# A change to a kernel

A Trainium2 kernel in Tile. Each change is traced through the code before it is run; then its result is given, and at the end why.

## The inputs

From the reference program:

~~~python
D_MODEL = 1024
BATCH = 1
SEQ = 256
DEPTH = 2
HEAD_DIM = 64
EPS = 1e-6
SWA_Q_HEADS = 8
SWA_KV_HEADS = 2
SWA_GROUP = SWA_Q_HEADS // SWA_KV_HEADS
WINDOW = 128
BLOCK = 128
SWA_WIDTH = SWA_Q_HEADS * HEAD_DIM
KV_WIDTH = SWA_KV_HEADS * HEAD_DIM
SSM_WIDTH = D_MODEL // 2
SSM_GROUP_CH = 16
SSM_GROUPS = SSM_WIDTH // SSM_GROUP_CH
SSM_STATE = 64
DT_MIN = 0.001
DT_MAX = 0.1
EVEN_IN = SWA_WIDTH + 2 * KV_WIDTH + SSM_WIDTH
EVEN_MIX = SWA_WIDTH + SSM_WIDTH
SB_HEADS = D_MODEL // HEAD_DIM
SB_WIDTH = SB_HEADS * HEAD_DIM
SB_BLOCK = 128
D_FF = -(-8 * D_MODEL // (3 * 256)) * 256
N_EVEN = (DEPTH + 1) // 2
N_ODD = DEPTH // 2
DEPTH_2 = 1
GLA_HEADS = 4
GLA_DK = 64
GLA_DV = 128
GLA_LOWRANK = 16
GLA_TAU = 16.0
GLA_CHUNK = 64
MOBA_HEADS = 8
MOBA_DH = 64
MOBA_BLOCK = 256
MOBA_TOPK = 3
MOBA_QCHUNK = 128
REL_BUCKETS = 32
REL_MAX_DIST = 128
MEM_LEN = 256
MEM_HEADS = 4
MEM_DH = 128
N_GROUPS = 4
EXPERTS_PER_GROUP = 8
N_EXPERTS = N_GROUPS * EXPERTS_PER_GROUP
def setup_inputs(seed=0):
    out = dict(first_inputs(seed))
    for name, value in second_inputs(seed + 1).items():
        if name != "x":
            out[name + "_2"] = value
    return out
def setup_inputs(seed=0):
    import zlib
    import numpy as np
    out = dict(_drawn_inputs(seed))
    spreads = {}
    factors = {'even_norm': 3.682,
     'q_norm': 5.761,
     'k_norm': 8.0,
     'sinks': 4.31,
     'ssm_a_re': 56.502,
     'ssm_c_im': 2.692,
     'ssm_b_glu': 8.0,
     'odd_norm': 2.729,
     'g_mem_2': 8.0,
     'g_mix_2': 3.109,
     'b_alpha_2': 3.601,
     'g_gla_head_2': 3.69,
     'g_cross_2': 8.0,
     'b_router_group_2': 28.896,
     'b_router_expert_2': 57.288,
     'g_final_2': 8.057,
     'g_moe_2': 8.0,
     'w_router_group_2': 2.77,
     'w_router_expert_2': 2.835}
    for name, (base, spread) in spreads.items():
        noise = np.random.default_rng([zlib.crc32(name.encode()), seed]).standard_normal(out[name].shape)
        drawn = base * np.exp(spread * noise) if base else spread * noise
        out[name] = __import__('jax').numpy.asarray(drawn.astype(out[name].dtype))
    for name, factor in factors.items():
        out[name] = (out[name] * factor).astype(out[name].dtype)
    return out
~~~

## The kernel

This version passes the check below. Parts that the changes do not touch are left out, as marked.

~~~python
import math
from contextlib import ExitStack
import numpy as np
import concourse.bass as bass
import concourse.tile as tile
from concourse import mybir
F32 = mybir.dt.float32
F32R = mybir.dt.float32r
BF16 = mybir.dt.bfloat16
I32 = mybir.dt.int32
AF = mybir.ActivationFunctionType
OP = mybir.AluOpType
AX = mybir.AxisListType
PSUM = bass.MemoryType.PSUM
P = 128
S = 256
D = 1024
EPS = 1e-6
NEG = -1e30
DFF = 2816
CAP = 64
# ... lines 22 to 37 left out
class K:
    def __init__(self, tc, a, out, stop=None):
        self.tc, self.nc, self.a, self.out, self.stop = tc, tc.nc, a, out, stop
        self.ctx = ExitStack()
        self.tg = 0
    def pool(self, name, bufs=1, ctx=None, **kw):
        if kw.get("space") != bass.MemoryType.DRAM:
            kw["reuse_waits"] = "tile"
        return (ctx or self.ctx).enter_context(self.tc.tile_pool(name=name, bufs=bufs, **kw))
# ... lines 47 to 52 left out
    def ps(self, name="ps"):
        return self.psum.tile([P, 512], F32, tag="ps", name=name)
# ... lines 55 to 59 left out
    def mm(self, out, lhsT, rhs, start, stop, **kw):
        self.lastmm = self.nc.tensor.matmul(out, lhsT, rhs, start=start, stop=stop, **kw).ins
# ... lines 62 to 66 left out
    def load(self, src):
        n1, n2 = src.shape[1], src.shape[2]
        w = self.wtile(n1, n2)
        self.nc.sync.dma_start(w, src)
        return w
    def wtile(self, n1, n2):
        self.nw += 1
        return self.wrot[self.nw % len(self.wrot)]().rearrange("p (a b) -> p a b", a=n1)
    def grow(self, name, nw, nh, nt, ctx=None):
        ctx = ctx or self.ctx
        keep = self.wrot, self.hrot, self.trot
# ... lines 78 to 85 left out
            self.hrot, self.nh = [lambda: pool.tile([P, 2048], F32R, tag="wh", name="wh")] * nh + self.hrot, -1
# ... lines 87 to 89 left out
        ctx = ExitStack()
        keep = self.wrot, self.hrot, self.nw, self.nh
# ... lines 92 to 94 left out
        self.wrot, self.hrot, self.nw, self.nh = self.wbase, self.hbase, -1, -1
# ... lines 96 to 126 left out
    def put_split(self, h, l, src, eng=None):
        return (self.nc.scalar.activation(h, src, AF.Copy).ins,
                (eng or self.nc.vector).tensor_tensor(l, src, h.bitcast(F32), op=OP.subtract).ins)
    def rsqrt(self, y, v, scale, pool, v2=None):
        V = self.nc.vector
# ... lines 132 to 140 left out
        V.tensor_scalar(yi, x.bitcast(I32), 1, None, op0=OP.arith_shift_right)
        V.tensor_scalar(xh, x, -0.5, None, op0=OP.mult)
        V.tensor_scalar(yi, yi, -1, 0x5F3759DF, op0=OP.mult, op1=OP.add)
        for _ in range(3):
# ... lines 145 to 151 left out
        return bass.AP(tensor=src.tensor, offset=src.offset, ap=[[0, P], [1, n]])
    def gain(self, src, q=None):
        g = self.gpool.tile([P, D], F32, tag="gain", name="gain")
        (q or self.nc.gpsimd).dma_start(g, self.bcast_row(src, D))
        return g
    def inv_rms(self, xt):
        ss = self.small.tile([P, 2], F32, tag="ss", name="ss")
        for c in range(2):
            junk = self.junkp.tile([P, 512], BF16, tag="junk", name="junk")
            self.nc.scalar.activation(junk, xt[:, c * 512:(c + 1) * 512], AF.Square, scale=1.0 / 32,
                                      accum_out=ss[:, c:c + 1])
        r = self.small.tile([P, 1], F32, tag="rstd", name="rstd")
        self.rsqrt(r, ss[:, 0:1], None, self.small, ss[:, 1:2])
        return r
    def xT_pair(self, name):
        return (self.xpool.tile([P, 8, S], F32R, tag="xTh", name=name + "h"),
                self.xpool.tile([P, 8, S], F32R, tag="xTl", name=name + "l"))
# ... lines 169 to 173 left out
    def gemm_ts(self, ps, halves, xp, cs=(0, 1)):
# ... lines 175 to 186 left out
    def ffn(self, x, i):
        nc, a = self.nc, self.a
        V = nc.vector
        wg, wu, wd = a["ffn_w_gate"][i], a["ffn_w_up"][i], a["ffn_w_down"][i]
# ... lines 191 to 196 left out
        nrm = self.norm = Norm(self, x, a["ffn_norm"][i], "fx")
        xp = nrm.xp
        yield
        with ExitStack() as ctx:
            acc = self.accs(ctx)
# ... lines 202 to 206 left out
            for j in range(n):
# ... lines 208 to 227 left out
                if 0 < j < n - 1:
                    piece = down(j - 1)
                    for t in range(2):
                        self.accumulate(acc, [piece], t, j == 1, False)
            self.nh = -1
            late = [down(n - 2), down(n - 1)]
            self.finish(x, acc, late, False)
    def ktiles(self, m):
        return [(m[0][:, k], m[1][:, k]) for k in range(m[0].shape[1])]
    def residual(self, x, acc, t, c):
        xs = x[:, t, c * 512:(c + 1) * 512]
        self.nc.vector.tensor_tensor(xs, xs, acc[t][c], op=OP.add)
    def accumulate(self, acc, pieces, t, first, last, cs=(0, 1)):
        ts = slice(t * P, (t + 1) * P)
        k = [(lhs[f], wp[f]) for lhs, wp in pieces for f in range(len(lhs))]
        for c in cs:
            cols = slice(c * 512, (c + 1) * 512)
            for i, ((lh, ll), (wh, wl)) in enumerate(k):
                self.mm3(acc[t][c], (lh[:, ts], ll[:, ts]), (wh[:, 0, cols], wl[:, 0, cols]),
                         first and i == 0, last and i == len(k) - 1)
    def out_proj(self, x, pieces, mp, skew=1, hooks=(), acc=None):
        ctx = ExitStack()
        acc = acc or self.accs(ctx)
        n = len(mp) // 2
        late = []
        for j in range(n):
# ... lines 254 to 256 left out
            if j < n - 1 - skew:
                for t in range(2):
                    self.accumulate(acc, [piece], t, j == 0, False)
            else:
                late.append(piece)
        self.finish(x, acc, late, len(late) == n)
        ctx.close()
    def finish(self, x, acc, late, first):
        self.norm = None
        self.pre_next()
        def done(t, c):
# ... lines 268 to 273 stand in the diff
        done(0, 0)
        done(0, 1)
        done(1, 0)
        self.accumulate(acc, late, 1, first, True, (1,))
        done(1, 1)
    def even(self, x):
        nc, a = self.nc, self.a
        ctx = ExitStack()
# ... lines 282 to 292 left out
        g = self.gain(a["even_norm"][0], nc.scalar)
# ... lines 294 to 297 left out
        for i in range(8):
            self.mm(warm[:, 0:P], self.ones, self.ones, True, True)
# ... lines 300 to 302 left out
        tu.append(self.load_cols(w, 1024))
        s5.load_rest()
        nrm = Norm(self, x, None, "ex", g=g)
        nrm.keep(s5.work().rearrange("p (t n) -> p t n", t=2))
        xp = nrm.xp
        for t in range(2):
            for c in range(2):
                nrm.part(t, c)
# ... lines 311 to 321 left out
        after = self.last[0]
# ... lines 323 to 333 left out
        for j in range(3):
# ... lines 335 to 344 left out
            pv = pq[j].rearrange("p (t h d) -> p t h d", t=2, d=64)
# ... lines 346 to 399 left out
        keep = self.hrot
        self.xgbuf = s5.work
# ... lines 402 to 423 left out
        ss = pool.tile([P, 2, 10], F32, tag="qss", name="qss")
        for t in range(2):
            for h in range(10):
                junk = self.junkp.tile([P, 512], BF16, tag="junk", name="junk")
# ... lines 428 to 461 left out
        self.last = self.put_split(mix[:, 0, :, ts], mix[:, 1, :, ts], o.rearrange("p (k n) -> p k n", k=4))
# ... lines 463 to 470 left out
        src = []
# ... lines 472 to 514 left out
        V = nc.vector
# ... lines 516 to 518 left out
        nrm = self.norm = Norm(self, x, a["odd_norm"][0], "ox")
        xp = nrm.xp
        yield
        ctx = ExitStack()
# ... lines 523 to 589 left out
                      acc=[[self.ps("acc") for _ in range(2)] for _ in range(2)])
        pctx.close()
        ctx.close()
    def stick(self, pp, q, k, v, mix, i):
        nc = self.nc
        V = nc.vector
# ... lines 596 to 603 left out
        nc.scalar.activation(e, e, AF.Exp, scale=-1.0)
        nc.scalar.activation(e, e, AF.Ln, bias=1.0)
        V.scalar_tensor_tensor(sp, zv, 0.0, e, op0=OP.max, op1=OP.add)
# ... lines 607 to 618 left out
        ps = z[:, 0]
        for par in range(2):
            pr = slice(64 * par, 64 * par + 64)
            hs = slice((2 * i + par) * 64, (2 * i + par) * 64 + 64)
# ... lines 623 to 625 left out
    def bias_table(self, tp, ctx):
        nc = self.nc
        bias = tp.tile([P, 8, 256], F32, name="bias")
        oh = self.b8("oh")
        val, oh = oh[0:8, 512:1024], oh[0:33, 0:512]
# ... lines 631 to 636 left out
        ps = self.pa("bt")
# ... lines 638 to 642 left out
        nc.gpsimd.dma_start(bias, bass.AP(tensor=dv.tensor, offset=dv.offset, ap=[[1, P], [512, 8], [1, 256]]))
        return bias
    def mixer(self, x):
        nc, a = self.nc, self.a
        V, G = nc.vector, nc.gpsimd
# ... lines 648 to 650 left out
        nrm = self.norm = Norm(self, x, a["g_mix_2"][0], "mx")
        xp = nrm.xp
        yield
        ctx = ExitStack()
        self.grow("m", 0, 0, 4, ctx)
        mp = self.pool("mix", 1, ctx)
# ... lines 657 to 671 left out
        pr = [self.ps("r") for _ in range(2)]
        for c in range(2):
            for j in range(2):
                self.gemm_ts(pr[j], w0[j], xp, (c,))
                if c + j == 0:
                    nrm.part(1, 1)
        r, R = nrm.both()
        Rb = R[:, None].to_broadcast([P, 2, S])
        for j in range(2):
            for t in range(2):
                nc.scalar.activation(rg[:, t, j * 256:(j + 1) * 256], pr[j][:, t * 256:(t + 1) * 256], AF.Silu,
                                     scale=r[:, t:t + 1])
        self.seg = mp.tile([P, 512], F32, name="seg")
        nc.gpsimd.memset(self.seg, 1.0)
        nc.gpsimd.memset(self.seg.rearrange("p (m c) -> p m c", c=64)[:, :, 0:1], 0.0)
        self.causal64 = mp.tile([P, 64], F32, name="causal64")
        nc.gpsimd.memset(self.causal64, 1.0)
        for g in range(2):
# ... lines 690 to 695 stand in the diff
        G.dma_start(bal, a["b_alpha_2"][0].rearrange("(f p) -> p f", p=P))
        wlr = mp.tile([P, 8, 16], F32)
        G.dma_start(wlr, w[:, 1536:1552].rearrange("(k p) n -> p k n", p=P))
        ggl = mp.tile([P, 512], F32)
        G.dma_start(ggl, bass.AP(tensor=a["g_gla_head_2"].tensor, offset=a["g_gla_head_2"].offset,
# ... lines 701 to 703 left out
        for j in range(2):
            ps = self.ps("gv")
            ts(ps, 512 + j * 256)
            for t in range(2):
                nc.scalar.activation(vg[:, t, j * 256:(j + 1) * 256], ps[:, t * 256:(t + 1) * 256], AF.Copy,
                                     scale=r[:, t:t + 1])
        for t in range(2):
            G.tensor_tensor(rg[:, t], rg[:, t], ggl, op=OP.mult)
        memn = self.mem_norm()
        next(memn)
        ps = self.ps("alr")
# ... lines 715 to 719 left out
        ps = self.ps("la")
# ... lines 721 to 724 left out
        for f in range(2):
            fs = slice(f * S, (f + 1) * S)
# ... lines 727 to 730 left out
        nc.scalar.activation(d1, d1, AF.Ln, bias=1.0)
        V.scalar_tensor_tensor(la, la, 0.0, d1, op0=OP.min, op1=OP.subtract)
        V.tensor_tensor_scan(cum, self.seg, la, 0.0, op0=OP.mult, op1=OP.add)
# ... lines 734 to 741 left out
        nc.scalar.activation(e2, d1, AF.Exp, scale=-1.0 / 16)
        nc.scalar.activation(e1, d1, AF.Exp, scale=1.0 / 16)
        nc.scalar.activation(e3, d2, AF.Exp, scale=-1.0 / 16)
        nc.scalar.activation(e4, cum, AF.Exp, scale=1.0 / 16)
        qb = self.b8("gqk").rearrange("p (i n) -> p i n", i=4)
        q, qs, ks, kl = [qb[:, i] for i in range(4)]
        V.scalar_tensor_tensor(two(q), two(psk[0]), 0.125, Rb, op0=OP.mult, op1=OP.mult)
        V.tensor_tensor(two(kr), two(psk[1]), Rb, op=OP.mult)
        V.tensor_tensor(ks, kr, e2, op=OP.mult)
        V.tensor_tensor(qs, q, e1, op=OP.mult)
        V.tensor_tensor(kl, kr, e3, op=OP.mult)
        V.tensor_tensor(q, q, e4, op=OP.mult)
        og = mp.tile([P, 2, 4, S], F32R, name="og")
        gla = self.gla(mp, q, qs, ks, kl, vg, rg, e4, og)
        bias = self.bias_table(op, octx)
# ... lines 757 to 808 left out
        keep = self.hrot
# ... lines 810 to 824 left out
        ps = self.pa("mo")
# ... lines 826 to 834 left out
        V = nc.vector
# ... lines 836 to 851 left out
        ps = self.pa("klT")
# ... lines 853 to 879 left out
        os_, sq = o[:, 0], o[:, 1]
# ... lines 881 to 900 left out
        ss = mp.tile([P, 8], F32, name="gss")
# ... lines 902 to 943 left out
    def mem(self, x):
        nc, a = self.nc, self.a
        V = nc.vector
# ... lines 947 to 951 left out
        nrm = self.norm = Norm(self, x, a["g_cross_2"][0], "cx")
        xp = nrm.xp
        yield
        self.nw = 0
        lq.append(self.load_cols(wq, 256))
        lv = [self.load_cols(wkv, 512 + j * 256) for j in range(2)]
        ctx = ExitStack()
        self.grow("ch", 0, 4, 0, ctx)
        mp = self.pool("mem", 1, ctx)
# ... lines 961 to 966 left out
        for j in range(2):
# ... lines 968 to 972 left out
            V.tensor_tensor(k[:, 2 * j:2 * j + 2], ps.rearrange("p (t n) -> p t n", t=2),
                            Rm[:, None].to_broadcast([P, 2, S]), op=OP.mult)
        wp = [[self.split(w[:, :, f * P:(f + 1) * P]) for f in range(2)] for w in lq]
        for j in range(2):
# ... lines 977 to 979 left out
            if j == 0:
                r, R = nrm.both()
            V.tensor_tensor(qT[:, 2 * j:2 * j + 2], ps.rearrange("p (t n) -> p t n", t=2),
                            R[:, None].to_broadcast([P, 2, S]), op=OP.mult)
        bp = self.b8_of(self.pool("memb", 2, ctx))
        att = [self.cross(mp, bp(), t, qT, k, v, om) for t in range(2)]
        for j in range(2):
# ... lines 987 to 991 left out
            for t in range(2):
                nc.scalar.activation(v[:, t, j * 256:(j + 1) * 256], ps[:, t * 256:(t + 1) * 256], AF.Copy,
                                     scale=rm[:, t:t + 1])
# ... lines 995 to 1001 left out
    def cross(self, pool, b, t, qT, k, v, om):
        ts = slice(t * P, (t + 1) * P)
# ... lines 1004 to 1007 left out
        pT = self.transpose_p(pool, b[:, 1024:], att, den, 4, S)
        yield
        ps = self.pa("co")
        for i, h in enumerate(self.parity(4)):
# ... lines 1012 to 1069 stand in the diff
        nc, a = self.nc, self.a
# ... lines 1071 to 1141 stand in the diff
            for t in range(2):
                for i in range(2):
                    e = 2 * p + i
                    V.tensor_scalar(ow[:, t, i * CAP:(i + 1) * CAP], io, rk[:, t, e:e + 1], Wt[:, t, e:e + 1],
                                    op0=OP.is_equal, op1=OP.mult)
            ps = self.ps("owT")
            for t in range(2):
                nc.tensor.transpose(ps[:, t * P:(t + 1) * P], ow[:, t], self.ident)
# ... lines 1150 to 1161 stand in the diff
                for c in range(2):
                    ch = [self.load(w[2 * p + i, c * 512:(c + 1) * 512, :].rearrange("(k p) n -> p k n", p=P))
                          for i in range(2)]
                    for k in range(4):
                        for i in range(2):
                            self.mm(ps[64 * i:64 * i + 64, :], xe[:, 4 * c + k, 64 * i:64 * i + 64],
# ... lines 1168 to 1217 stand in the diff
        V.tensor_copy(mi, mx)
        most = nc.values_load(mi, min_val=0, max_val=S)
        wg, wu, wd = (a[n][0] for n in ("w_exp_gate_2", "w_exp_up_2", "w_exp_down_2"))
        with tc.If(most > CAP):
# ... lines 1222 to 1228 stand in the diff
                for t in range(2):
                    for c in range(2):
# ... lines 1231 to 1251 stand in the diff
                                nc.scalar.activation(hT[:, f], hT[:, f], AF.Silu)
# ... lines 1253 to 1280 stand in the diff
    def consts(self):
        nc = self.nc
        cp = self.cpool
        self.ones = cp.tile([P, P], F32, name="ones")
        nc.vector.memset(self.ones, 1.0)
        self.ident = cp.tile([P, P], F32, name="ident")
        nc.gpsimd.memset(self.ident, 1.0)
        nc.gpsimd.affine_select(out=self.ident, in_=self.ident, pattern=[[-1, P]], compare_op=OP.is_equal,
                                fill=0.0, base=0, channel_multiplier=1)
# ... lines 1290 to 1296 stand in the diff
        a = self.a
# ... lines 1298 to 1303 stand in the diff
    def run(self):
        nc, a = self.nc, self.a
        self.cpool = self.pool("const")
        self.small = self.pool("small", 2)
        self.gpool = self.pool("gain", 1)
        self.junkp = self.pool("junk", 1)
        self.xpool = self.pool("xT", 1)
        self.nw = self.nh = self.nt = 0
        self.hold, self.low = [], None
        self.wrot, self.hrot, self.trot = [], [], []
        self.grow("a", 3, 4, 0)
        self.wbase, self.hbase, self.hbpool = self.wrot, self.hrot, self.hpool
        self.psum = self.pool("psum", 4, space=PSUM)
        x = self.cpool.tile([P, 2, D], F32, name="x")
        self.consts()
        self.nrm = self.pool("nrm", 1, side="right")
# ... lines 1320 to 1322 left out
        names = [name for name, _ in stages]
        stages = stages[:names.index(self.stop)] if self.stop in names else stages
        self.nexts = [s for _, s in stages]
# ... lines 1326 to 1330 left out
        self.trot = [self.b8_of(self.pool(f"bt{i}", 1, side="right")) for i in range(2)]
        self.xgbuf = self.trot[0]
        for _, stage in stages:
            if stage in self.nexts:
                self.pre_next()
            for _ in stage:
                pass
        if self.stop:
            if self.stop == "mem":
                self.memctx.close()
            for t in range(2):
                nc.sync.dma_start(self.out[0, t * P:(t + 1) * P, :], x[:, t])
        self.ctx.close()
# ... lines 1344 to 1362 stand in the diff
            k.nc.scalar.activation(self.xp[0][sl], pv, AF.Copy)
        else:
            ins = k.put_split(self.xp[0][sl], self.xp[1][sl], pv)
            if self.pool is k.nrm:
                k.hold = list(ins)
    def keep(self, xg):
        self.xg, self.kept = xg, True
    def rms(self):
        k, nc, pool = self.k, self.k.nc, self.pool
        V = nc.vector
        ss = pool.tile([P, 2, 2], F32, tag="nss", name="nss")
        for t in range(2):
            for c in range(2):
                junk = k.junkp.tile([P, 512], BF16, tag="junk", name="junk")
                nc.scalar.activation(junk, self.x[:, t, c * 512:(c + 1) * 512], AF.Square, scale=1.0 / 32,
                                     accum_out=ss[:, t, c:c + 1])
        V.tensor_tensor(ss[:, :, 0], ss[:, :, 0], ss[:, :, 1], op=OP.add)
# ... lines 1380 to 1385 stand in the diff
        dg = pool.tile([P, 2, P], F32, tag="ndg", name="ndg")
        V.tensor_tensor(dg, k.ident[:, None].to_broadcast([P, 2, P]), r[:, :, None].to_broadcast([P, 2, P]),
                        op=OP.mult)
        ps = k.ps("R")
        k.mm(ps[:, 0:S], k.ones, dg.rearrange("p t n -> p (t n)"), True, True)
        R = pool.tile([P, S], F32, tag="nR", name="nR")
        nc.scalar.activation(R, ps[:, 0:S], AF.Copy)
        return R
    def both(self):
        r = self.rms()
        return r, self.spread(r)
class S5:
# ... lines 1398 to 1409 left out
    def zeros(self):
        k, G = self.k, self.nc.gpsimd
        self.T = self.fp.tile([P, 2, 16, 64], F32, name="T")
        self.Q = self.fp.tile([P, 2, 16, 5, 32], F32, name="Q")
        G.memset(self.Q.rearrange("p c s k q -> p (c s k q)"), 0.0)
# ... lines 1415 to 1417 left out
    def load_b(self):
        nc, a = self.nc, self.k.a
        self.bn = self.r0[:, 1024:1536].rearrange("p (c s q) -> p c s q", c=2, s=16)
        for c, n in enumerate(("ssm_b_re", "ssm_b_im")):
            nc.sync.dma_start(self.bn[:, c], bass.AP(tensor=a[n].tensor, offset=a[n].offset,
# ... lines 1423 to 1439 left out
    def cmul(self, out, f, y, n):
        V = self.nc.vector
        t1 = self.tp.tile([P, n, 16], F32, tag="cm1", name="cm1")
        t2 = self.tp.tile([P, n, 16], F32, tag="cm2", name="cm2")
# ... lines 1444 to 1452 left out
        V = nc.vector
# ... lines 1454 to 1456 left out
        ps = k.pa("s5p")
# ... lines 1458 to 1464 left out
        V.tensor_tensor(th, ai, dt, op=OP.mult)
        V.tensor_tensor(adt, ar, dt, op=OP.mult)
# ... lines 1467 to 1485 left out
        den, t1, t2, t3 = sm("den"), cx("t1", 2), cx("t2", 2), cx("t3")
# ... lines 1487 to 1494 left out
        V.tensor_tensor(t1, t1, t2, op=OP.add)
# ... lines 1496 to 1504 left out
        V.tensor_tensor(self.mag4, mag, mag, op=OP.mult)
        V.tensor_tensor(self.mag4, self.mag4, self.mag4, op=OP.mult)
# ... lines 1507 to 1514 left out
        V, G = nc.vector, nc.gpsimd
# ... lines 1516 to 1548 left out
        V = nc.vector
# ... lines 1550 to 1562 left out
        self.D0 = k.gpool.tile([P, D], F32, tag="gain", name="D0").rearrange("p (s a) -> p s a", s=16)
# ... lines 1564 to 1567 left out
        self.cd = cd = sp.tile([P, 2, 16, 16], F32, name="cd")
# ... lines 1569 to 1578 left out
        ps = k.pa("s5d")
# ... lines 1580 to 1584 left out
        G = nc.gpsimd
        self.KT = k.xpool.tile([P, 16, 4, 32], F32, tag="xTh", name="KT")
        self.clear = G.memset(self.KT.rearrange("p s b q -> p (s b q)"), 0.0).ins
        self.ub = self.work()
        Q, cd, d2 = self.Q, self.cd, self.d2
# ... lines 1590 to 1636 left out
        self.pv, self.H = {}, {}
    def states_in(self, j):
        pv = self.k.ps("v").rearrange("p (c t a) -> p c t a", c=2, t=4)
# ... lines 1640 to 1642 left out
        self.pv[j] = pv
    def step(self, j):
        nc, k = self.nc, self.k
        V = nc.vector
# ... lines 1647 to 1649 left out
        A, Gs, H = w8[:, 0:2], w8[:, 2], w8[:, 3]
        rot = self.T[:, :, None, 4 * j:4 * j + 4].rearrange("p i c t a -> p i c (t a)").to_broadcast([P, 2, 2, 256])
        pv = self.pv[j].rearrange("p c t a -> p c (t a)")
# ... lines 1653 to 1676 left out
        V = nc.vector
# ... lines 1678 to 1730 left out
~~~

## The check

Each version is built for the chip and then run in the instruction-level simulator with its race detector on. The run must end, and the outputs must be finite and agree with the reference within bounds. A version can fail by a data race, a semaphore race, a deadlock, NaN or inf, wrong values, a read of memory that it has not written, or a refusal by the build. The simulator fills memory that was never written with NaN and refuses most reads of bytes that still belong to an earlier tile. Tile gives a tile its slot at its first write; tiles of one tag take their slots in the order in which the code first writes them, while other ready work may be reordered; a deadlock over slots is found when the kernel is built.

## Change 1, to the kernel above

~~~diff
--- before.py
+++ after.py
@@ -268,6 +268,8 @@
             self.residual(x, acc, t, c)
             if self.norm and (t, c) != (1, 1):
                 self.norm.part(t, c)
+                if self.norm.fast:
+                    self.norm.rms_part(t, c)
         for i, piece in enumerate(late):
             self.accumulate(acc, [piece], 0, first and i == 0, i == len(late) - 1)
         self.accumulate(acc, late, 1, first, True, (0,))
@@ -690,6 +692,7 @@
             pr = slice(64 * g, 64 * g + 64)
             nc.gpsimd.affine_select(out=self.causal64[pr], in_=self.causal64[pr], pattern=[[1, 64]],
                                     compare_op=OP.is_ge, fill=0.0, base=0, channel_multiplier=-1)
+        G.tensor_tensor(self.wr, self.wr, self.gcol[:, :, None].to_broadcast([P, 8, 36]), op=OP.mult)
         wau = mp.tile([16, 256], F32)
         G.dma_start(wau, a["w_alpha_up_2"][0])
         bal = mp.tile([P, 2], F32)
@@ -1012,58 +1015,55 @@
             for b in range(2):
                 self.mm(ps[:, h * P:(h + 1) * P], v[:, b, h * P:(h + 1) * P], pT[:, b, i], b == 0, b == 1)
         self.put_split(om[:, 0, :, ts], om[:, 1, :, ts], ps.rearrange("p (k n) -> p k n", k=4))
-    def first_of(self, pool, ge, seg, n):
+    def first_of(self, pool, ge, seg, n, name):
         V = self.nc.vector
         c = pool.tile([P, 2, n], F32, name="fo_c", tag=f"fo_c{n}")
-        o = pool.tile([P, 2, n], F32, name="fo_o", tag=f"fo_o{n}")
+        o = pool.tile([P, 2, n], F32, name=name)
         V.tensor_tensor_scan(c.rearrange("p t n -> p (t n)"), seg[:, 0:2 * n], ge.rearrange("p t n -> p (t n)"), 0.0,
                              op0=OP.mult, op1=OP.add)
         V.scalar_tensor_tensor(o, c, 1.0, ge, op0=OP.is_equal, op1=OP.mult)
         return o
-    def route(self, pool, lg, seg4, seg32):
+    def route(self, pool, lg, seg4, seg8):
         nc = self.nc
         V = nc.vector
         gl, el = lg[:, :, 0:4], lg[:, :, 4:36]
         def t2(name, *n):
             return pool.tile([P, 2, *n], F32, name=name)
+        def groups(m):
+            return m.rearrange("p t (g e) -> p t g e", g=4)
         def over(m, n):
-            return m[:, :, None].to_broadcast([P, 2, n])
-        gm, ngm, eg, gs = t2("gm"), t2("ngm"), t2("eg", 4), t2("gs")
+            return m[..., None].to_broadcast(list(m.shape) + [n])
+        m1, m2, gm = t2("m1", 4), t2("m2", 4), t2("gm")
+        e32, ge, em = t2("e32", 32), t2("ge", 4), t2("em", 32)
+        V.tensor_reduce(m1, groups(el), axis=AX.X, op=OP.max)
         V.tensor_reduce(gm, gl, axis=AX.X, op=OP.max)
-        ge = t2("ge", 4)
+        V.tensor_tensor(groups(e32), groups(el), over(m1, 8), op=OP.is_ge)
         V.tensor_tensor(ge, gl, over(gm, 4), op=OP.is_ge)
-        og = self.first_of(pool, ge, seg4, 4)
-        pen = t2("pen", 4)
-        V.tensor_scalar(pen, og, 1.0, -NEG, op0=OP.subtract, op1=OP.mult)
-        em = t2("em", 32)
-        V.tensor_tensor(em.rearrange("p t (g e) -> p t g e", g=4), el.rearrange("p t (g e) -> p t g e", g=4),
-                        pen[:, :, :, None].to_broadcast([P, 2, 4, 8]), op=OP.add)
-        m1, m2, e32 = t2("m1"), t2("m2"), t2("e32", 32)
-        V.tensor_reduce(m1, em, axis=AX.X, op=OP.max)
-        V.tensor_tensor(e32, em, over(m1, 32), op=OP.is_ge)
-        o1 = self.first_of(pool, e32, seg32, 32)
-        A, Wt = t2("A", 32), t2("Wt", 32)
-        V.scalar_tensor_tensor(em, o1, 2.0 * NEG, em, op0=OP.mult, op1=OP.add)
-        V.tensor_copy(A, o1)
-        V.tensor_reduce(m2, em, axis=AX.X, op=OP.max)
-        V.tensor_tensor(e32, em, over(m2, 32), op=OP.is_ge)
-        o2 = self.first_of(pool, e32, seg32, 32)
-        V.tensor_tensor(A, A, o2, op=OP.add)
+        o1 = self.first_of(pool, e32, seg8, 32, "o1")
+        og = self.first_of(pool, ge, seg4, 4, "og")
+        V.scalar_tensor_tensor(em, o1, 2.0 * NEG, el, op0=OP.mult, op1=OP.add)
+        V.tensor_reduce(m2, groups(em), axis=AX.X, op=OP.max)
+        V.tensor_tensor(groups(o1), groups(o1), over(og, 8), op=OP.mult)
+        V.tensor_tensor(groups(e32), groups(em), over(m2, 8), op=OP.is_ge)
+        o2 = self.first_of(pool, e32, seg8, 32, "o2")
+        V.tensor_tensor(groups(o2), groups(o2), over(og, 8), op=OP.mult)
+        A, Wt = pool.tile([P, 2, 32], BF16, name="A"), t2("Wt", 32)
+        V.tensor_tensor(A, o1, o2, op=OP.add)
         yield A
+        ngm, eg, gs = t2("ngm"), t2("eg", 4), t2("gs")
         V.tensor_scalar(ngm, gm, -1.0, None, op0=OP.mult)
         for t in range(2):
             nc.scalar.activation(eg[:, t], gl[:, t], AF.Exp, bias=ngm[:, t:t + 1], accum_out=gs[:, t:t + 1])
         V.reciprocal(gs, gs)
-        p2, d, w2 = t2("p2"), t2("d"), t2("w2")
+        p2, d = t2("p2", 4), t2("d", 4)
         V.tensor_tensor(p2, m2, m1, op=OP.subtract)
         nc.scalar.activation(p2, p2, AF.Exp)
         V.tensor_scalar(d, p2, 1.0, None, op0=OP.add)
         V.reciprocal(d, d)
-        V.tensor_tensor(d, d, gs, op=OP.mult)
-        V.tensor_tensor(w2, d, p2, op=OP.mult)
-        V.tensor_tensor(Wt, A, o2, op=OP.subtract)
-        V.tensor_tensor(Wt, Wt, over(d, 32), op=OP.mult)
-        V.tensor_tensor(o2, o2, over(w2, 32), op=OP.mult)
+        V.tensor_tensor(d, d, over(gs, 4), op=OP.mult)
+        V.tensor_tensor(p2, d, p2, op=OP.mult)
+        V.tensor_tensor(groups(Wt), groups(o1), over(d, 8), op=OP.mult)
+        V.tensor_tensor(groups(o2), groups(o2), over(p2, 8), op=OP.mult)
         V.tensor_tensor(Wt, Wt, o2, op=OP.add)
         yield Wt
     def moe(self, x):
@@ -1071,71 +1071,67 @@
         V = nc.vector
         wg, wu, wd = (a[n][0] for n in ("w_exp_gate_2", "w_exp_up_2", "w_exp_down_2"))
         xT = self.xpool.tile([P, 8, S], F32, tag="xTh", name="rT")
-        nrm = self.norm = Norm(self, x, a["g_moe_2"][0], None, [xT])
-        xg = self.trot[-1]().rearrange("p (t n) -> p t n", t=2)
-        nrm.keep(xg)
+        nrm = self.norm = Norm(self, x, None, None, [xT])
+        nrm.fast = True
         wr, br = self.wr, self.br
         yield
         ctx = ExitStack()
-        nw = 9
+        nw = 11
         wpool = self.pool("moew", nw, ctx)
-        rp = self.pool("moer", 2, ctx)
         mp = self.pool("moe", 1, ctx)
         b, hb = self.wbase[0], self.hbpool
-        self.wrot = ([lambda: self.xpool.tile([P, 2048], F32, tag="xTl", name="w")] + [b] * 3
-                     + [lambda: hb.tile([P, 2048], F32, tag="wh", name="w")] * 4
-                     + [lambda: wpool.tile([P, 2048], F32, tag="w", name="w")] * nw
-                     + [self.trot[0], lambda: self.xpool.tile([P, 2048], F32, tag="xTh", name="w")])
+        mw = [lambda: wpool.tile([P, 2048], F32, tag="w", name="w")] * nw
+        self.wrot = (self.trot + mw[:1] + [lambda: self.xpool.tile([P, 2048], F32, tag="xTl", name="w")] + [b] * 3
+                     + [lambda: hb.tile([P, 2048], F32, tag="wh", name="w")] * 4 + mw[1:]
+                     + [lambda: self.xpool.tile([P, 2048], F32, tag="xTh", name="w")])
         self.nw = -1
         io = mp.tile([P, CAP], F32)
-        nc.gpsimd.iota(io, pattern=[[1, CAP]], base=0, channel_multiplier=0, allow_small_or_imprecise_dtypes=True)
-        seg4 = mp.tile([P, 2, 4], F32)
-        seg32 = mp.tile([P, 2, 32], F32)
-        for q in (seg4, seg32):
+        nc.gpsimd.iota(io, pattern=[[1, CAP]], base=1, channel_multiplier=0, allow_small_or_imprecise_dtypes=True)
+        seg4 = mp.tile([P, 8], F32)
+        seg8 = mp.tile([P, 64], F32)
+        for q, n in ((seg4, 4), (seg8, 8)):
             nc.gpsimd.memset(q, 1.0)
-            nc.gpsimd.memset(q[:, :, 0:1], 0.0)
-        seg4, seg32 = [q.rearrange("p t n -> p (t n)") for q in (seg4, seg32)]
+            nc.gpsimd.memset(q.rearrange("p (m n) -> p m n", n=n)[:, :, 0:1], 0.0)
         lg = mp.tile([P, 2, 36], F32, name="lg")
         pl = [self.ps("rt") for _ in range(2)]
         for t in range(2):
             if t:
                 nrm.part(1, 1)
-                r = nrm.rms()
+                nrm.rms_part(1, 1)
             for k in range(8):
                 self.mm(pl[t][:, 0:36], xT[:, k, t * P:(t + 1) * P], wr[:, k], k == 0, k == 7)
+        r = nrm.r
         for t in range(2):
             V.scalar_tensor_tensor(lg[:, t], pl[t][:, 0:36], r[:, t:t + 1], br, op0=OP.mult, op1=OP.add)
-        routes = self.route(mp, lg, seg4, seg32)
+        routes = self.route(mp, lg, seg4, seg8)
         A = next(routes)
         ps = self.ps("rk")
-        for t in range(2):
-            self.mm(ps[:, t * 32:(t + 1) * 32], self.before, A[:, t], True, t == 0)
-        self.mm(ps[:, 32:64], self.ones, A[:, 0], False, True)
+        self.mm(ps[:, 0:64], self.before, A.rearrange("p t n -> p (t n)"), True, False)
+        self.mm(ps[:, 32:64], self.ones16, A[:, 0], False, True)
         rk = mp.tile([P, 2, 32], F32, name="rk")
         V.scalar_tensor_tensor(rk, ps[:, 0:64].rearrange("p (t n) -> p t n", t=2), 1.0, A, op0=OP.add, op1=OP.mult)
-        V.tensor_scalar(rk, rk, -1.0, None, op0=OP.add)
         pctx = ExitStack()
         acc = self.accs(pctx)
         def gather(p):
-            oh = rp.tile([P, 2, P], F32, tag="oh", name="oh")
+            oh = mp.tile([P, 2, P], F32, tag="oh", name="oh")
             for t in range(2):
                 for i in range(2):
                     e = 2 * p + i
                     V.tensor_scalar(oh[:, t, i * CAP:(i + 1) * CAP], io, rk[:, t, e:e + 1], r[:, t:t + 1],
                                     op0=OP.is_equal, op1=OP.mult)
-            xe = rp.tile([P, 8, P], F32, tag="xe", name="xe")
+            xe = mp.tile([P, 8, P], F32, tag="xe", name="xe")
             yield xe
+            n = 4 if p else 2
             for c in range(2):
                 ps = self.ps("xg")
                 for i in range(4):
                     k = 4 * c + i
                     for t in range(2):
-                        self.mm(ps[:, i * P:(i + 1) * P], xg[:, t, k * P:(k + 1) * P], oh[:, t], t == 0, t == 1)
-                pv = ps.rearrange("p (k n) -> p k n", k=4)
-                if c == 0:
-                    nc.scalar.activation(xe[:, 0:4], pv, AF.Copy)
-                else:
-                    V.tensor_copy(xe[:, 4:8], pv)
+                        self.mm(ps[:, i * P:(i + 1) * P], x[:, t, k * P:(k + 1) * P], oh[:, t], t == 0, t == 1)
+                for i in range(0, 4, n):
+                    ks = slice(4 * c + i, 4 * c + i + n)
+                    V.tensor_tensor(xe[:, ks], ps[:, i * P:(i + n) * P].rearrange("p (k n) -> p k n", k=n),
+                                    self.gcol[:, ks, None].to_broadcast([P, n, P]), op=OP.mult)
                 yield
         def scatter(p):
             ow = mp.tile([P, 2, P], F32, tag="ow", name="ow")
@@ -1150,12 +1146,15 @@
             ot = mp.tile([P, 2, P], F32, tag="ot", name="ot")
             V.tensor_copy(ot, ps[:, 0:256].rearrange("p (t n) -> p t n", t=2))
             return ot
-        gf = self.gain(a["g_final_2"])
         nxt = gather(0)
         xe = next(nxt)
         next(nxt)
         Wt = next(routes)
         for p in range(16):
+            last = p == 15
+            if last:
+                gf = self.final_gain()
+            y = self.gpool.tile([P, 2, 512], F32, tag="gain", name="y")
             hs = []
             for w in (wg, wu):
                 ps = self.ps("gu")
@@ -1168,50 +1167,82 @@
                                     ch[i][:, k], c == 0 and k == 0, c == 1 and k == 3)
                     next(nxt, None)
                 hs.append(ps)
-            s = mp.tile([P, 512], F32, tag="hs", name="hs")
+            s = y[:, 0]
             nc.scalar.activation(s, hs[0], AF.Silu)
             V.tensor_tensor(s, s, hs[1], op=OP.mult)
             ot = scatter(p)
-            if p < 15:
+            if not last:
                 nxt = gather(p + 1)
                 xe = next(nxt)
                 next(nxt)
                 next(nxt)
+            else:
+                self.tc.keep_in_program_order(nc.scalar.preload_act_table_set("sqrt_and_others"))
+                o, xo = self.wtile(2, D), self.wtile(2, D)
+                fin = Norm(self, xo, None, None, ())
             ps = self.ps("hT")
             for f in range(4):
                 nc.tensor.transpose(ps[:, f * P:(f + 1) * P], s[:, f * P:(f + 1) * P], self.ident)
             hT = mp.tile([P, 4, P], F32, tag="hT", name="hT")
             nc.scalar.activation(hT, ps.rearrange("p (f n) -> p f n", f=4), AF.Copy)
-            yp = [self.ps("y0"), self.ps("y1")]
-            for c in range(2):
-                ch = [self.load(wd[2 * p + i, c * 256:(c + 1) * 256, :].rearrange("(k p) n -> p k n", p=P))
-                      for i in range(2)]
-                for h in range(2):
-                    for k in range(2):
-                        for i in range(2):
-                            self.mm(yp[h][64 * i:64 * i + 64, :], hT[:, 2 * c + k, 64 * i:64 * i + 64],
-                                    ch[i][:, k, h * 512:(h + 1) * 512], c == 0 and k == 0, c == 1 and k == 1)
-            y = mp.tile([P, 2, 512], F32, tag="y", name="y")
-            nc.scalar.activation(y[:, 0], yp[0], AF.Copy)
-            V.tensor_copy(y[:, 1], yp[1])
-            for t in range(2):
-                for c in range(2):
-                    self.mm(acc[t][c], ot[:, t], y[:, c], p == 0, p == 15)
-        for t in range(2):
-            for c in range(2):
-                self.residual(x, acc, t, c)
+            for h in range(2):
+                cs = slice(h * 512, (h + 1) * 512)
+                ch = []
+                for i in range(2):
+                    src = wd[2 * p + i, :, cs].rearrange("(k p) n -> p k n", p=P)
+                    if last and h == 1 and i == 1:
+                        ch.append(self.wtile(4, 512))
+                        for k in range(4):
+                            nc.sync.dma_start(ch[i][:, k], src[:, k])
+                    else:
+                        ch.append(self.load(src))
+                yp = self.ps("y")
+                for k in range(4):
+                    for i in range(2):
+                        self.mm(yp[64 * i:64 * i + 64, :], hT[:, k, 64 * i:64 * i + 64], ch[i][:, k], k == 0, k == 3)
+                if h == 0 or last:
+                    nc.scalar.activation(y[:, h], yp, AF.Copy)
+                else:
+                    V.tensor_copy(y[:, h], yp)
+                for t in range(2):
+                    self.mm(acc[t][h], ot[:, t], y[:, h], p == 0, last)
+                    if last:
+                        V.tensor_tensor(xo[:, t, cs], x[:, t, cs], acc[t][h], op=OP.add)
+                        self.final(xo, gf, o, fin, t, h)
         pctx.close()
-        if not self.stop:
-            o = self.wtile(2, D)
-            self.final(x, gf, o)
-            self.spill(x, xg, nrm, r, rk, A, Wt, mp, gf, o)
+        self.spill(x, xo, nrm, r, rk, A, Wt, mp, gf, o)
         ctx.close()
-    def spill(self, x, xg, nrm, r, rk, A, Wt, mp, gf, o):
+    def final_gain(self):
+        nc = self.nc
+        w = self.wtile(2, D)
+        row = self.a["g_final_2"]
+        nc.sync.dma_start(w[0:1, 1], row.rearrange("(o n) -> o n", o=1))
+        for c in range(2):
+            cs = slice(c * 512, (c + 1) * 512)
+            ps = self.ps("gf")
+            self.mm(ps, self.ones[0:1], w[0:1, 1, cs], True, True)
+            nc.scalar.activation(w[:, 0, cs], ps, AF.Copy)
+        return w[:, 0]
+    def final(self, x, g, o, fin, t, c):
+        nc = self.nc
+        V = nc.vector
+        xs, gs, os_ = [[v[:, t, k * 512:(k + 1) * 512] if v is not g else v[:, k * 512:(k + 1) * 512]
+                        for k in range(2)] for v in (x, g, o)]
+        fin.rms_part(t, c)
+        if c == 0:
+            nc.gpsimd.tensor_tensor(os_[0], xs[0], gs[0], op=OP.mult)
+            return
+        r = fin.r[:, t:t + 1]
+        V.scalar_tensor_tensor(os_[1], xs[1], r, gs[1], op0=OP.mult, op1=OP.mult)
+        nc.scalar.activation(os_[0], os_[0], AF.Copy, scale=r)
+        for k in range(2):
+            nc.sync.dma_start(self.out[0, t * P:(t + 1) * P, k * 512:(k + 1) * 512], os_[k])
+    def spill(self, x, xo, nrm, r, rk, A, Wt, mp, gf, o):
         nc, a, tc = self.nc, self.a, self.tc
         V = nc.vector
         ps = self.ps("cnt")
         for t in range(2):
-            self.mm(ps[0:1, 0:32], self.ones[:, 0:1], A[:, t], t == 0, t == 1)
+            self.mm(ps[0:1, 0:32], self.ones16[:, 0:1], A[:, t], t == 0, t == 1)
         mx = mp.tile([1, 1], F32)
         mi = mp.tile([1, 1], I32)
         V.tensor_reduce(mx, ps[0:1, 0:32], axis=AX.X, op=OP.max)
@@ -1222,7 +1253,7 @@
             with tc.tile_pool(name="spd", bufs=1, space=bass.MemoryType.DRAM) as dp:
                 dw = dp.tile([P, 2, 32], F32, name="dw")
                 wv = mp.tile([P, 2, 32], F32, name="wv")
-                V.scalar_tensor_tensor(wv, rk, float(CAP), Wt, op0=OP.is_ge, op1=OP.mult)
+                V.scalar_tensor_tensor(wv, rk, float(CAP), Wt, op0=OP.is_gt, op1=OP.mult)
                 nc.sync.dma_start(dw, wv)
                 R = nrm.spread(r)
                 xT = self.wtile(8, S)
@@ -1231,21 +1262,25 @@
                         ps = self.ps("spT")
                         for i in range(4):
                             k = 4 * c + i
-                            nc.tensor.transpose(ps[:, i * P:(i + 1) * P], xg[:, t, k * P:(k + 1) * P], self.ident)
-                        nc.scalar.activation(xT[:, 4 * c:4 * c + 4, t * P:(t + 1) * P],
-                                             ps.rearrange("p (k n) -> p k n", k=4), AF.Copy)
+                            nc.tensor.transpose(ps[:, i * P:(i + 1) * P], x[:, t, k * P:(k + 1) * P], self.ident)
+                        ks = slice(4 * c, 4 * c + 4)
+                        V.tensor_tensor(xT[:, ks, t * P:(t + 1) * P], ps.rearrange("p (k n) -> p k n", k=4),
+                                        self.gcol[:, ks, None].to_broadcast([P, 4, P]), op=OP.mult)
                 hT = self.wtile(8, S)
                 hT, up = hT[:, 0:4], hT[:, 4]
+                cg = [self.wtile(4, 512) for _ in range(2)]
+                cd = [self.wtile(2, D) for _ in range(2)]
                 with tc.For_i(0, 32) as e:
                     we = mp.tile([P, 2, 1], F32, name="we")
                     nc.sync.dma_start(we, dw[:, :, bass.ds(e, 1)])
                     for i, w in enumerate((wg, wu)):
-                        ch = [self.load(w[bass.ds(e, 1), c * 512:(c + 1) * 512, :]
-                                        .rearrange("o (k p) n -> p (o k) n", p=P)) for c in range(2)]
+                        for c in range(2):
+                            nc.sync.dma_start(cg[c], w[bass.ds(e, 1), c * 512:(c + 1) * 512, :]
+                                              .rearrange("o (k p) n -> p (o k) n", p=P))
                         for f in range(4):
                             ps = self.ps("spg")
                             for k in range(8):
-                                self.mm(ps[:, 0:S], ch[k // 4][:, k % 4, f * P:(f + 1) * P], xT[:, k],
+                                self.mm(ps[:, 0:S], cg[k // 4][:, k % 4, f * P:(f + 1) * P], xT[:, k],
                                         k == 0, k == 7)
                             if i == 0:
                                 V.tensor_tensor(hT[:, f], ps[:, 0:S], R, op=OP.mult)
@@ -1253,28 +1288,21 @@
                             else:
                                 V.tensor_tensor(up, ps[:, 0:S], R, op=OP.mult)
                                 V.tensor_tensor(hT[:, f], hT[:, f], up, op=OP.mult)
-                    ch = [self.load(wd[bass.ds(e, 1), c * 256:(c + 1) * 256, :]
-                                    .rearrange("o (k p) n -> p (o k) n", p=P)) for c in range(2)]
+                    for c in range(2):
+                        nc.sync.dma_start(cd[c], wd[bass.ds(e, 1), c * 256:(c + 1) * 256, :]
+                                          .rearrange("o (k p) n -> p (o k) n", p=P))
                     for t in range(2):
                         for c in range(2):
                             y = self.ps("spy")
                             for f in range(4):
                                 self.mm(y, hT[:, f, t * P:(t + 1) * P],
-                                        ch[f // 2][:, f % 2, c * 512:(c + 1) * 512], f == 0, f == 3)
-                            xs = x[:, t, c * 512:(c + 1) * 512]
+                                        cd[f // 2][:, f % 2, c * 512:(c + 1) * 512], f == 0, f == 3)
+                            xs = xo[:, t, c * 512:(c + 1) * 512]
                             V.scalar_tensor_tensor(xs, y, we[:, t], xs, op0=OP.mult, op1=OP.add)
-                self.final(x, gf, o)
-    def final(self, x, g, o):
-        nc = self.nc
-        V = nc.vector
-        for t in range(2):
-            for c in range(2):
-                cs = slice(c * 512, (c + 1) * 512)
-                V.tensor_tensor(o[:, t, cs], x[:, t, cs], g[:, cs], op=OP.mult)
-            r = self.inv_rms(x[:, t])
-            nc.scalar.activation(o[:, t, 0:512], o[:, t, 0:512], AF.Copy, scale=r)
-            V.tensor_scalar(o[:, t, 512:], o[:, t, 512:], r, None, op0=OP.mult)
-            nc.sync.dma_start(self.out[0, t * P:(t + 1) * P, :], o[:, t])
+                fin = Norm(self, xo, None, None, ())
+                for t in range(2):
+                    for c in range(2):
+                        self.final(xo, gf, o, fin, t, c)
     def lazy(self, f, *a):
         yield
         f(*a)
@@ -1290,7 +1318,9 @@
     def late_consts(self):
         nc = self.nc
         cp = self.pool("late", side="right")
-        self.before = cp.tile([P, P], F32, name="before")
+        self.ones16 = cp.tile([P, P], BF16, name="ones16")
+        nc.gpsimd.memset(self.ones16, 1.0)
+        self.before = cp.tile([P, P], BF16, name="before")
         nc.gpsimd.memset(self.before, 1.0)
         nc.gpsimd.affine_select(out=self.before, in_=self.before, pattern=[[1, P]], compare_op=OP.is_gt,
                                 fill=0.0, base=0, channel_multiplier=-1)
@@ -1298,6 +1328,8 @@
         self.wr = cp.tile([P, 8, 36], F32, name="wr")
         nc.gpsimd.dma_start(self.wr[:, :, 0:4], a["w_router_group_2"][0].rearrange("(k p) n -> p k n", p=P))
         nc.gpsimd.dma_start(self.wr[:, :, 4:36], a["w_router_expert_2"][0].rearrange("(k p) n -> p k n", p=P))
+        self.gcol = cp.tile([P, 8], F32, name="gcol")
+        nc.gpsimd.dma_start(self.gcol, a["g_moe_2"][0].rearrange("(k p) -> p k", p=P))
         self.br = cp.tile([P, 36], F32, name="br")
         nc.gpsimd.dma_start(self.br[:, 0:4], self.bcast_row(a["b_router_group_2"][0], 4))
         nc.gpsimd.dma_start(self.br[:, 4:36], self.bcast_row(a["b_router_expert_2"][0], 32))
@@ -1344,19 +1376,21 @@
 class Norm:
     def __init__(self, k, x, g_row, name, xp=None, g=None, pool=None):
         self.k, self.x, self.pool = k, x, pool or k.nrm
-        self.g = k.gain(g_row) if g is None else g
+        self.g = k.gain(g_row) if g is None and g_row is not None else g
         self.xp = k.xT_pair(name) if xp is None else xp
         self.xg, self.kept = None, False
+        self.r, self.q, self.fast = None, [None, None], False
     def part(self, t, c):
         k = self.k
         cs = slice(c * 512, (c + 1) * 512)
-        if self.xg is None or (t, c) == (1, 1) and not self.kept:
-            self.xg = k.xgbuf().rearrange("p (t n) -> p t n", t=2)
         if self.g is not None:
+            if self.xg is None or (t, c) == (1, 1) and not self.kept:
+                self.xg = k.xgbuf().rearrange("p (t n) -> p t n", t=2)
             k.nc.vector.tensor_tensor(self.xg[:, t, cs], self.x[:, t, cs], self.g[:, cs], op=OP.mult)
+        xg = self.x if self.xg is None else self.xg
         ps = k.ps("psT")
         for i in range(4):
-            k.nc.tensor.transpose(ps[:, i * P:(i + 1) * P], self.xg[:, t, (4 * c + i) * P:(4 * c + i + 1) * P], k.ident)
+            k.nc.tensor.transpose(ps[:, i * P:(i + 1) * P], xg[:, t, (4 * c + i) * P:(4 * c + i + 1) * P], k.ident)
         sl = (slice(None), slice(4 * c, 4 * c + 4), slice(t * P, (t + 1) * P))
         pv = ps.rearrange("p (k n) -> p k n", k=4)
         if len(self.xp) == 1:
@@ -1380,6 +1414,24 @@
         r = pool.tile([P, 2], F32, tag="nr", name="nr")
         k.rsqrt(r, ss[:, :, 0], 1.0, pool)
         return r
+    def rms_part(self, t, c):
+        k, nc, pool = self.k, self.k.nc, self.pool
+        V = nc.vector
+        if self.r is None:
+            self.r = pool.tile([P, 2], F32, tag="nr", name="nr")
+        ss, y, v, u = (pool.tile([P, 1], F32, tag=f"q{n}{t}", name=f"q{n}{t}") for n in "syvu") if c == 0 else self.q[t]
+        self.q[t] = ss, y, v, u
+        junk = k.junkp.tile([P, 512], BF16, tag="junk", name="junk")
+        nc.scalar.activation(junk, self.x[:, t, c * 512:(c + 1) * 512], AF.Square, scale=1.0 / 32,
+                             accum_out=(ss, y)[c])
+        if c == 0:
+            V.tensor_scalar(ss, ss, EPS, None, op0=OP.add)
+            return
+        nc.scalar.activation(u, y, AF.Sqrt, bias=ss)
+        V.tensor_scalar(v, y, ss, -0.5, op0=OP.add, op1=OP.mult)
+        V.reciprocal(y, u)
+        V.tensor_scalar(u, y, y, v, op0=OP.mult, op1=OP.mult)
+        V.scalar_tensor_tensor(self.r[:, t:t + 1], u, 1.5, y, op0=OP.add, op1=OP.mult)
     def spread(self, r):
         k, nc, pool = self.k, self.k.nc, self.pool
         V = nc.vector
~~~

### Trace

1. Hunks in order, without judgement.
 - `finish`: adds `self.norm.rms_part(t, c)` after `part` when `fast`.
 - `mixer`: GpSimd scales `self.wr` in place by `self.gcol`.
 - `first_of`/`route`: per-group top-2 with named output tiles; `A` becomes BF16.
 - `moe` head: the norm gets no gain row; `wrot` is reordered; `io` starts at 1; `seg8` is new.
 - `gather`: reads `x` directly, applies `gcol` on evacuation, and `oh`/`xe` move to a one-buffer pool.
 - Expert loop: `y` takes tag `"gain"`; `o`, `xo`, `fin` appear at p = 15; `wd` is loaded by column half.
 - `final_gain` is new; `final` is rewritten per (t, c).
 - `spill`: uses `x`, `xo`, `cg`, `cd`, `is_gt`, and a second `fin`.
 - `late_consts`: adds `ones16`, BF16 `before`, and `gcol`.
 - `Norm`: gain is optional; `rms_part` is new, with tags `"nr"` and `q{s,y,v,u}{t}`.

2. `finish` and `rms_part`. The calls arrive as (0,0), (0,1), (1,0), and then `moe` makes (1,1).
 - At c = 0, ss becomes the half sum plus EPS. At c = 1, u = sqrt(y + ss), v = -0.5(y + ss), y = 1/u, u = y·y·v, and r = (u + 1.5)·y.
 - That is one Newton step for the inverse root, and it is sound.
 - `bias=ss` is a [P,1] operand, which the Trainium skill page "ScalarE: Activation LUTs" allows. The two columns of `self.r` are both written before `lg` reads them.

3. Gain folding. Are `wr` and `gcol` loaded before the product? `late_consts` writes both by DMA, and the multiply in `mixer` accesses the same tiles, so Tile orders it. Both operands are in SBUF, legal for GpSimd. `xT` is now ungained and `wr` carries the gain, so the logits keep their value.

4. Routing.
 - `first_of` takes `seg[:, 0:2 * n]`. For n = 32 that is 64 columns, and `seg8` is [P,64] with a reset every 8. For n = 4 it is 8 columns, and `seg4` is [P,8].
 - `o1` is the first maximum in each group. `em` pushes it down by 2·NEG, `m2` is the second maximum, and `og` masks both choices.
 - The weights are d = gs/(1 + exp(m2 - m1)) and d·exp(m2 - m1), per group and then masked.
 - The matmul over `before` and `ones16` sums zeros and ones from BF16 into fp32, which is exact.
 - Ranks are now one higher and unselected entries are 0. `io` has base 1, and `rk > CAP` replaces `rk - 1 >= CAP`, so these agree.

5. `rk` PSUM group. The first matmul starts columns 0:64 and the second adds onto 32:64 with `start` false. No second start intervenes in that bank, so the accumulation holds.

6. `gather`. For p = 0, n = 2; afterwards n = 4. With c = 1, n = 2, i = 2, `ks` is 6:8 and PSUM columns 256:512, so the shapes match. One PSUM input and one broadcast SBUF input are within VectorE's limit.

7. Weight rotation. `wrot` has 2 + 1 + 1 + 3 + 4 + 10 + 1 = 22 entries. Could a late `wtile` displace `gf`, `o` or `xo`, which `spill` still reads?
 - From `gf`: 1, then 8 gate/up loads, then `o` and `xo`, then 4 down loads, then 6 in `spill` (`xT`, `hT`, two `cg`, two `cd`).
 - The total is 21, below 22, so no slot comes round to `gf`.
 - The loop body no longer calls `self.load`, so nothing more is drawn.

8. The `"gain"` tag. `y` is allocated each p, with `s = y[:, 0]`. The transposes read `s` before `y[:, 0]` is overwritten by the `yp` copy. The last reader is the `acc` matmul, and then the next `y` may start. `gf` lives in a weight slot, so it does not compete.

9. Tag `"nr"`. Which tiles use it, and until when?
 - The pool is `self.nrm = self.pool("nrm", 1, side="right")`, one buffer per tag.
 - Norm's constructor has `pool or k.nrm`. The router norm is `Norm(self, x, None, None, [xT])` and the output norm is `fin = Norm(self, xo, None, None, ())`; both therefore use `k.nrm`.
 - Each gets `self.r = pool.tile([P, 2], F32, tag="nr", name="nr")`. Two different tiles compete for one slot.
 - The router tile: `r = nrm.r`, read by `lg`, by every `gather` up to the one for pair 15, and finally in `spill` by `R = nrm.spread(r)`. `spread` reads it in `r[:, :, None].to_broadcast([P, 2, P])`.
 - The `fin` tile: created at p = 15, h = 0, t = 0 and first written at p = 15, h = 1, t = 0 by `V.scalar_tensor_tensor(self.r[:, t:t + 1], ...)`.
 - Order in the code: the `fin` write in the expert loop comes first; `self.spill(x, xo, nrm, r, ...)` comes after `pctx.close()`.

10. Can the slot come free earlier? The slot is released only after all accessors of the router's `r`, and the last is inside `tc.If(most > CAP)`.
 - That block is scheduled as a unit, so its `spread` cannot be hoisted alone ahead of the expert loop's end.
 - The block itself follows the loop's work: inside it `xo` is read and written, and `self.final(xo, gf, o, fin, t, c)` rewrites `o` and `self.out`, after the loop's `final` has used them.
 - The loop's `final` needs `r = fin.r[:, t:t + 1]`, whose first write waits for the slot.
 - The cycle is: `fin.r` write waits for release of `nrm.r`; that waits for `spread` in the If; the If waits for the loop's `final`; `final` waits for `fin.r`.
 - Whether the branch is taken at run time does not matter, since the read is traced when the kernel is built.

11. Did the previous version carry this overlap? Its output norm was `r = self.inv_rms(x[:, t])`, from `small` with tag `"rstd"`, so the router's `nr` tile had no rival before `spill`. The clash is new with `rms_part`. The statistics tags `qs0` and so on of the router norm are finished before `fin` takes them, so those do not block. The third `nr` tile, in the If, is written after `spread`.

12. Remaining places.
 - `final`: GpSimd multiplies `xo` by `gf` in SBUF only, and ScalarE scales half 0 after that product.
 - `final_gain`: K = 1 with `ones[0:1]` and `w[0:1, 1, cs]`, both at partition 0, broadcasts the row. It reads only the bytes the DMA wrote.
 - The split `wd` loads fill all four k slices.
 - What `reuse_waits="tile"` changes in detail is not shown; nothing printed gives a second `nr` slot.

13. Weighing. Arithmetic, shapes and rotation close. The one-slot `nr` tag is asked to hold the output norm's inverse root while the router's is still to be read in `spill`, on every schedule. The forecast is a slot deadlock found while the kernel is built, before any value is computed.

Verdict before the run: it deadlocks (chance of passing: 6 in 100).

### Result

The version deadlocked.

~~~text
DeadlockException: Deadlock detected!
Tile nr_11496 (needed by I-11540, InstTensorScalarPtr from kernel.py::1434) is waiting for a slot of tag 'nr' (without tag= or offset=, a tile's tag is its name) of pool 'nrm' (bufs=1); all of that tag's slots are held by nr_9288.
If the tiles on a line above must be live at the same time, raise bufs= for their tag or give some of them another tag.
  line 1779, in kernel: with tile.TileContext(nc) as tc:
~~~

## Trying a fix

Steps 9 and 10 found it: nr_11496 is `fin.r`, whose first write I-11540 at line 1434 is the last line of `rms_part`; nr_9288 is the router's `self.r`, held for `spread`. The repair must keep both live, so only output norms take another tag.

~~~diff
--- before.py
+++ after.py
@@ -1419,5 +1419,6 @@
         V = nc.vector
         if self.r is None:
-            self.r = pool.tile([P, 2], F32, tag="nr", name="nr")
+            tag = "nr" if len(self.xp) else "fr"
+            self.r = pool.tile([P, 2], F32, tag=tag, name=tag)
         ss, y, v, u = (pool.tile([P, 1], F32, tag=f"q{n}{t}", name=f"q{n}{t}") for n in "syvu") if c == 0 else self.q[t]
         self.q[t] = ss, y, v, u
~~~

The router norm has `[xT]` and keeps `nr`; both output norms have `()` and take `fr`. The loop's `fr` tile is last read by its `final`, before the one in the If is written, so one slot serves both. The pool grows by a [P, 2] fp32 slot, 8 bytes of data per partition before padding. Tight SBUF space, or a later fault that the failed build hid, remains possible; neither appears in the printed counts. Chance of passing: 85 in 100.

The patched version passed the check.

The run confirms that the router's `nr` tile and the output norms' `fr` tile can coexist, and that the added slot fits; it was not run on a chip. The patch cures the fault for the check, adds no order and gives up no part of the change, only one small slot. The try's "must keep both live" is too strong: `nrm.spread(r)` taken before the expert loop would also end the router tile's use in time.

## Why change 1 failed

The rule is the one in the message: tiles of one tag that must be live together need more slots or different tags. The pool `self.nrm = self.pool("nrm", 1, side="right")` gives each tag one slot. Before the change, the output norm took its inverse root through `inv_rms` from `small`, under tag `"rstd"`, so nothing in the expert loop asked for the router's slot.

On a chip. The build stops while the instructions are being ordered, so no program exists and nothing reaches a chip.

The trace in hindsight. Steps 9 and 10 decided it, and both hold. Step 7's total stands when recounted: 1 + 8 + 2 + 4 + 6 = 21 draws against 22 entries. Step 11 names the old protection correctly. The message settles the doubt about `reuse_waits="tile"` left open in step 12: it gives `bufs=1` and one holder. In the patched version the loop's `fin` and the branch's `fin` share the tag `fr`, and the build accepts that order; step 11's third tile under tag `nr` was not run.

To carry over. When a helper that allocates fixed tags from a one-buffer pool gains a second user, find the last access to the first user's tile, conditional blocks included, and check that it can come before the second user's first write. Where it cannot, raise `bufs` for the tag, give one tile another tag, or move the late access earlier.
